# A change to a kernel

A Trainium2 kernel in Tile. Each change is traced through the code before it is run; then its result is given, and at the end why.

## The inputs

From the reference program:

~~~python
D_MODEL = 1024
BATCH = 1
SEQ = 512
DEPTH = 1
PLE_DIM = 256
D_POOL = 512
POOL_WINDOWS = (2, 4, 8, 16)
N_POOL_GROUPS = len(POOL_WINDOWS)
POOL_GROUP = D_POOL // N_POOL_GROUPS
D_ATTN = D_MODEL - D_POOL
N_HEADS = 8
HEAD_DIM = D_ATTN // N_HEADS
MOBA_BLOCK = 256
MOBA_TOPK = 3
Q_CHUNK = 32
NUM_BUCKETS = 32
MAX_DISTANCE = 128
D_FF = 2816
CONV_WIDTH = 3
EPS = 1e-6
D_IN = D_POOL + 3 * D_ATTN
kernel_name = "hybrid_pool_moba_convffn_block"
_drawn_inputs = setup_inputs
def setup_inputs(seed: int = 0) -> dict:
    key = jax.random.key(seed)
    ks = jax.random.split(key, 20)
    f32 = jnp.float32
    nrm = lambda k, shape, s: jax.random.normal(k, shape, f32) * s
    gain = lambda k: 1.0 + nrm(k, (DEPTH, D_MODEL), 0.05)
    return {
        "x": nrm(ks[0], (BATCH, SEQ, D_MODEL), 1.0),
        "p": nrm(ks[1], (DEPTH, BATCH, SEQ, PLE_DIM), 1.0),
        "rel_bias": nrm(ks[2], (NUM_BUCKETS, N_HEADS), 0.5),
        "g_mix_pre": gain(ks[3]),
        "g_mix_post": gain(ks[4]),
        "g_ffn_pre": gain(ks[5]),
        "g_ffn_post": gain(ks[6]),
        "w_in": nrm(ks[7], (DEPTH, D_MODEL, D_IN), D_MODEL ** -0.5),
        "w_pool": nrm(ks[8], (DEPTH, N_POOL_GROUPS, POOL_GROUP, POOL_GROUP), POOL_GROUP ** -0.5),
        "pool_scale": 1.0 + nrm(ks[9], (DEPTH, D_POOL), 0.1),
        "w_out": nrm(ks[10], (DEPTH, D_MODEL, D_MODEL), D_MODEL ** -0.5),
        "w_up": nrm(ks[11], (DEPTH, D_MODEL, 2 * D_FF), D_MODEL ** -0.5),
        "conv_w": nrm(ks[12], (DEPTH, CONV_WIDTH, D_FF), CONV_WIDTH ** -0.5),
        "conv_b": nrm(ks[13], (DEPTH, D_FF), 0.02),
        "w_down": nrm(ks[14], (DEPTH, D_FF, D_MODEL), D_FF ** -0.5),
        "w_ple": nrm(ks[15], (DEPTH, PLE_DIM, D_MODEL), PLE_DIM ** -0.5),
        "w_ple_gate": nrm(ks[16], (DEPTH, D_MODEL, D_MODEL), D_MODEL ** -0.5),
    }
def setup_inputs(seed=0):
    import zlib
    import numpy as np
    out = dict(_drawn_inputs(seed))
    spreads = {}
    factors = {'conv_b': 5.198}
    for name, (base, spread) in spreads.items():
        noise = np.random.default_rng([zlib.crc32(name.encode()), seed]).standard_normal(out[name].shape)
        drawn = base * np.exp(spread * noise) if base else spread * noise
        out[name] = __import__('jax').numpy.asarray(drawn.astype(out[name].dtype))
    for name, factor in factors.items():
        out[name] = (out[name] * factor).astype(out[name].dtype)
    return out
~~~

## The kernel

This version passes the check below.

~~~python
import math
from contextlib import ExitStack
import numpy as np
import concourse.bass as bass
import concourse.tile as tile
from concourse import mybir
from concourse._compat import with_exitstack
from concourse.masks import make_identity
F32 = mybir.dt.float32
F32R = mybir.dt.float32r
AF = mybir.ActivationFunctionType
ALU = mybir.AluOpType
PSUM = bass.MemoryType.PSUM
DRAM = bass.MemoryType.DRAM
P = 128
S = 512
D = 1024
NT = S // P
KD = D // P
PLE = 256
H = 8
DH = 64
FF = 2816
NF = FF // P
EPS = 1e-6
VW = 640
MASKED = 3.0e38
GELU_C = math.sqrt(2.0 / math.pi)
GELU_A = 0.044715
class _Weights:
    RAW, PAIRS = 2, 6
    def __init__(self, nc, pool):
        self.nc, self.pool = nc, pool
        self.chunks, self.raw, self.pairs = [], {}, {}
        self.loaded = self.split = self.used = 0
    def cols(self, w, col):
        self.chunks.append((w[:, col:col + 256].rearrange("(k p) c -> p k c", p=P), 2))
    def rows(self, w, k0, n, col, width):
        src = w[k0 * P:(k0 + n) * P, col:col + width]
        self.chunks.append((src.rearrange("(k p) c -> p k c", p=P), 1))
    def load(self, between=None):
        c = self.loaded
        src, _ = self.chunks[c]
        raw = self.pool.tile([P, 2048], F32, tag="raw", name=f"raw{c}", bufs=self.RAW)
        self.raw[c] = raw.rearrange("p (a b) -> p a b", a=src.shape[1])
        n = 2 if c < 2 else 1
        step = src.shape[1] // n
        for i in range(n):
            part = slice(i * step, (i + 1) * step)
            self.nc.sync.dma_start(self.raw[c][:, part, :], src[:, part, :])
            if between is not None:
                between(i)
        self.loaded += 1
    def ahead(self, n):
        while self.split < min(self.used + n, 2 * len(self.chunks)):
            c, s = divmod(self.split, 2)
            while self.loaded <= c:
                self.load()
            raw, axis = self.raw[c], self.chunks[c][1]
            half = raw.shape[axis] // 2
            part = slice(s * half, (s + 1) * half)
            view = raw[:, part, :] if axis == 1 else raw[:, :, part]
            pair = []
            for kind in "hl":
                t = self.pool.tile([P, 1024], F32R, tag="w" + kind, name=f"w{kind}{self.split}", bufs=self.PAIRS)
                pair.append(t.rearrange("p (a b) -> p a b", a=view.shape[1]))
            self.nc.scalar.copy(pair[0], view)
            self.nc.vector.tensor_sub(pair[1], view, pair[0].bitcast(F32))
            self.pairs[self.split] = pair
            self.split += 1
            if s == 1:
                del self.raw[c]
                while self.loaded < min(c + 1 + self.RAW, len(self.chunks)):
                    self.load()
    def take(self):
        self.ahead(1)
        self.used += 1
        return self.pairs.pop(self.used - 1)
@with_exitstack
def hybrid_layer(ctx, tc, x, p, rel_bias, g_mix_pre, g_mix_post, g_ffn_pre, g_ffn_post, w_in, w_pool,
                 pool_scale, w_out, w_up, conv_w, conv_b, w_down, w_ple, w_ple_gate, onehot, out):
    nc = tc.nc
    act, dve, pool, pe, sp = nc.scalar, nc.vector, nc.gpsimd, nc.tensor, nc.sync
    const = ctx.enter_context(tc.tile_pool(name="const", bufs=1))
    small = ctx.enter_context(tc.tile_pool(name="small", bufs=6))
    keep = ctx.enter_context(tc.tile_pool(name="keep", bufs=1))
    wts = ctx.enter_context(tc.tile_pool(name="wts", bufs=1))
    psum = ctx.enter_context(tc.tile_pool(name="psum", bufs=1, space=PSUM))
    dram = ctx.enter_context(tc.tile_pool(name="dram", bufs=1, space=DRAM))
    banks = {"mm": 2, "s": 3, "pt": 3}
    def bank(name, tag="mm"):
        return psum.tile([P, 512], F32, tag=tag, name=name, bufs=banks[tag])
    W = _Weights(nc, wts)
    for k0 in (0, 4):
        W.rows(w_in, k0, 4, 1536, 512)
    W.cols(w_in, 512)
    W.cols(w_in, 1024)
    W.cols(w_in, 0)
    W.cols(w_in, 768)
    W.cols(w_in, 1280)
    W.cols(w_in, 256)
    for n in range(2):
        for k0 in (0, 4):
            W.rows(w_out, k0, 4, 512 * n, 512)
    for fb in range(NF // 2):
        W.cols(w_up, 256 * fb)
        W.cols(w_up, FF + 256 * fb)
        if fb == 0:
            W.rows(w_ple, 0, 2, 0, D)
    for _ in range(2):
        for fb in range(NF // 2):
            W.rows(w_down, 2 * fb, 2, 0, D)
    for n in range(2):
        for k0 in (0, 4):
            W.rows(w_ple_gate, k0, 4, 512 * n, 512)
    def mm3(o, st, mv, first, last):
        pe.matmul(o, st[1], mv[0], start=first, stop=False)
        pe.matmul(o, st[0], mv[1], start=False, stop=False)
        pe.matmul(o, st[0], mv[0], start=False, stop=last)
    def split(pair, src):
        act.copy(pair[0], src)
        dve.tensor_sub(pair[1], src, pair[0].bitcast(F32))
    ident = const.tile([P, P], F32, name="ident")
    make_identity(nc, ident)
    cols = const.tile([P, 4 * NF + 4], F32, name="cols")
    cw = cols[:, :4 * NF].rearrange("p (w f) -> p w f", w=4)
    pscale = cols[:, 4 * NF:]
    mhalf = const.tile([P, 1], F32, name="mhalf")
    pool.memset(mhalf, -0.5)
    def gains(pl, g, name):
        t = pl.tile([P, D], F32, name=name)
        pool.dma_start(t, bass.AP(tensor=g.tensor, offset=g.offset, ap=[[0, P], [1, D]]))
        return t
    def mean_square(src, junk, name):
        ms = small.tile([P, 1], F32, tag="ms", name=name)
        act.activation(junk, src, AF.Square, scale=D ** -0.5, accum_out=ms)
        return ms
    def rstd_of(ms, name, add=EPS):
        r = small.tile([P, 1], F32, tag="rstd", name=name)
        pool.tensor_scalar(r, ms, add, None, op0=ALU.add)
        pool.tensor_tensor(out=r, in0=r, in1=mhalf, op=ALU.pow)
        return r
    hT = [keep.tile([P, NT, KD, P], F32R, name=f"hT{i}") for i in range(2)]
    def put_transposed(t, src, tag):
        for c in range(2):
            ps = bank(f"tr{t}_{c}", tag)
            for k in range(4):
                pe.transpose(ps[:, k * P:(k + 1) * P], src[:, (4 * c + k) * P:(4 * c + k + 1) * P], ident)
            split([q[:, t, 4 * c:4 * c + 4] for q in hT], ps.rearrange("p (k q) -> p k q", k=4))
    def h_moving(k, half=None):
        part = slice(0, NT) if half is None else slice(2 * half, 2 * half + 2)
        return [q[:, part, k, :] for q in hT]
    def h_stationary(t, k):
        return [q[:, t, k, :] for q in hT]
    def token_product(o, t, subs, ks, first, last, st):
        for k in ks:
            mm3(o, st(t, k), [q[:, k % 2, :] for q in subs[k // 2]], first and k == ks[0], last and k == ks[-1])
    ph1 = ExitStack()
    yt_pool = ph1.enter_context(tc.tile_pool(name="yt", bufs=1, side="right"))
    yT = [yt_pool.tile([P, KD, S], F32R, name=f"yT{i}") for i in range(2)]
    at = ExitStack()
    ap_ = at.enter_context(tc.tile_pool(name="attn", bufs=1, reuse_waits="tile"))
    V = ap_.tile([P, NT, H // 2, 2, 2, DH], F32R, name="V")
    early_ctx = ExitStack()
    early = early_ctx.enter_context(tc.tile_pool(name="early", bufs=1))
    ones = early.tile([1, P], F32, name="ones")
    pool.memset(ones, 1.0)
    g_row = early.tile([1, D], F32, name="g_row")
    xs = [early.tile([P, D], F32, name=f"xa{t}") for t in range(NT)]
    def load_x(t):
        sp.dma_start(xs[t], x[t * P:(t + 1) * P, :])
    sp.dma_start(g_row, bass.AP(tensor=g_mix_pre.tensor, offset=g_mix_pre.offset, ap=[[0, 1], [1, D]]))
    load_x(0)
    W.load(lambda i: load_x(1) if i == 1 else None)
    W.load(lambda i: load_x(2) if i == 1 else None)
    load_x(3)
    oh = early.tile([32, VW], F32, name="oh")
    pool.dma_start(oh, onehot)
    rb = early.tile([32, H], F32, name="rb")
    pool.dma_start(rb, rel_bias)
    W.load()
    rows = early.tile([4 * NF + 4, P], F32, name="rows")
    sp.dma_start(rows[:3 * NF], conv_w.rearrange("w (f p) -> (w f) p", p=P))
    sp.dma_start(rows[3 * NF:4 * NF], conv_b.rearrange("(f p) -> f p", p=P))
    sp.dma_start(rows[4 * NF:], pool_scale.rearrange("(g p) -> g p", p=P))
    idle = bank("idle", "mm")
    def busy(n):
        for _ in range(n):
            pe.transpose(idle[:, :P], ident, ident)
    busy(8)
    g_ps = [bank(f"g_pre{c}", "s") for c in range(2)]
    for c in range(2):
        pe.matmul(g_ps[c], ones, g_row[:, c * 512:(c + 1) * 512], start=True, stop=True)
    busy(5)
    hn = {}
    def first_norm(t):
        hn[t] = early.tile([P, D], F32, tag="hn", name=f"hn{t}", bufs=2)
        r = rstd_of(mean_square(xs[t], hn[t], f"msx{t}"), f"rx{t}")
        for c in range(2):
            part = slice(c * 512, (c + 1) * 512)
            dve.scalar_tensor_tensor(hn[t][:, part], xs[t][:, part], r, g_ps[c], op0=ALU.mult, op1=ALU.mult)
    vps = {}
    def keep_values(t):
        v = vps[t].rearrange("p (g e d) -> p g e d", e=2, d=DH)
        for e in range(2):
            split((V[:, t, :, e, e, :], V[:, t, :, e, 1 - e, :]), v[:, :, e, :])
    def value_part(t, ks, first, last):
        if first:
            vps[t] = bank(f"v{t}")
        token_product(vps[t], t, vsub, ks, first, last, h_stationary)
    vsub = []
    first_norm(0)
    W.ahead(1)
    put_transposed(0, hn[0], "pt")
    vb = early.tile([H, VW], F32, name="vb")
    vb_ps = [bank("vb0", "s"), bank("vb1", "pt")]
    for c in range(2):
        pe.matmul(vb_ps[c][:H, :VW // 2], rb, oh[:, c * VW // 2:(c + 1) * VW // 2], start=True, stop=True)
    W.ahead(2)
    first_norm(1)
    vsub += [W.take() for _ in range(2)]
    value_part(0, range(4), True, False)
    vsub += [W.take() for _ in range(2)]
    first_norm(2)
    put_transposed(1, hn[1], "pt")
    for c in range(2):
        act.mul(vb[:, c * VW // 2:(c + 1) * VW // 2], vb_ps[c][:H, :VW // 2], -1.0)
    pool.memset(vb[:, S:], MASKED)
    value_part(0, range(4, KD), False, True)
    first_norm(3)
    put_transposed(2, hn[2], "pt")
    keep_values(0)
    value_part(1, range(KD), True, True)
    scr = dram.tile([H, P, VW], F32, name="scr")
    sp.dma_start(scr, vb[:, None, :].to_broadcast([H, P, VW]))
    T = {}
    def load_bias(hp):
        T[hp] = ap_.tile([P, 2, S], F32, tag="T", name=f"T{hp}", bufs=2)
        sp.dma_start(T[hp], bass.AP(tensor=scr.tensor, offset=scr.offset + 2 * hp * P * VW + 127,
                                    ap=[[VW - 1, P], [P * VW, 2], [1, S]]))
    load_bias(0)
    load_bias(1)
    put_transposed(3, hn[3], "pt")
    ps = bank("rows", "pt")
    pe.transpose(ps[:, :4 * NF + 4], rows, ident[:4 * NF + 4, :4 * NF + 4])
    act.copy(cols, ps[:, :4 * NF + 4])
    W.ahead(2)
    keep_values(1)
    value_part(2, range(KD), True, True)
    keep_values(2)
    value_part(3, range(KD), True, True)
    keep_values(3)
    early_ctx.close()
    ap2 = at.enter_context(tc.tile_pool(name="attn2", bufs=1, reuse_waits="tile"))
    wpool = ap2.tile([P, S], F32, tag="t", name="wpool", bufs=1).rearrange("p (g d) -> p g d", g=4)
    sp.dma_start(wpool, w_pool.rearrange("g c d -> c g d"))
    wp = [ap2.tile([P, 4, P], F32R, name=f"wp{i}") for i in range(2)]
    inv_count = ap2.tile([P, 16], F32, name="inv_count")
    pool.iota(inv_count, pattern=[[1, 16]], base=1, channel_multiplier=0, allow_small_or_imprecise_dtypes=True)
    dve.reciprocal(inv_count, inv_count)
    ub = [ap2.tile([P, 16 + S], F32, name=f"u{i}") for i in range(3)]
    for u in ub:
        pool.memset(u[:, :16], 0.0)
    def project(name, tag="mm", n=3):
        w = W.take()
        ps = bank(name, tag)
        for k in range(KD):
            mm3(ps, [q[:, k, :] for q in w], h_moving(k), k == 0, k == KD - 1)
        W.ahead(n)
        return ps
    Q, KH, KL, L = {}, {}, {}, {}
    halves = (slice(0, DH), slice(DH, P))
    def query(hp):
        ps = project(f"q{hp}")
        for e in range(2):
            h, own = 2 * hp + e, halves[e]
            Q[h] = ap2.tile([P, S], F32R, tag=f"Q{e}", name=f"Q{h}", bufs=2)
            act.mul(Q[h][own, :], ps[own, :], -(DH ** -0.5))
            dve.scalar_tensor_tensor(Q[h][halves[1 - e], :], ps[own, :], -(DH ** -0.5), Q[h][own, :].bitcast(F32),
                                     op0=ALU.mult, op1=ALU.subtract)
    def key(hp):
        ps = project(f"k{hp}")
        KL[hp] = ap2.tile([P, S], F32R, tag="KL", name=f"KL{hp}", bufs=2)
        for e in range(2):
            h, own = 2 * hp + e, halves[e]
            KH[h] = ap2.tile([P, S], F32R, tag=f"KH{e}", name=f"KH{h}", bufs=2)
            act.copy(KH[h][own, :], ps[own, :])
            act.copy(KH[h][halves[1 - e], :], ps[own, :])
            dve.tensor_sub(KL[hp][own, :], ps[own, :], KH[h][own, :].bitcast(F32))
    place = {3: (0, 0, 768), 2: (1, 0, 384), 1: (2, 0, 128), 0: (2, 256, 0)}
    def scores(h):
        hp, e = divmod(h, 2)
        own = halves[e]
        bk = [bank(f"s{h}_{b}", "s") for b in range(3)]
        for i, (b, c, _) in place.items():
            q, n = slice(i * P, (i + 1) * P), max(i + 1, 2) * P
            pe.matmul(bk[b][:, c:c + n], Q[h][:, q], KH[h][:, :n], start=True, stop=False)
            pe.matmul(bk[b][:, c:c + n], Q[h][own, q], KL[hp][own, :n], start=False, stop=True)
        L[h] = ap2.tile([P, 1280], F32, tag="L", name=f"L{h}", bufs=1)
        m = small.tile([P, 12], F32, tag="m", name=f"m{h}", bufs=2)
        for i, (b, c, o) in place.items():
            n = (i + 1) * P
            l = L[h][:, o:o + n]
            dve.tensor_tensor_reduce(out=l, in0=bk[b][:, c:c + n], in1=T[hp][:, e, S - n:], scale=1.0, scalar=MASKED,
                                     op0=ALU.add, op1=ALU.min, accum_out=m[:, i:i + 1])
            act.activation(l, l, AF.Exp, bias=m[:, i:i + 1], scale=-1.0, accum_out=m[:, 4 + i:5 + i])
        if e and hp < 2:
            load_bias(hp + 2)
        dve.reciprocal(m[:, 8:], m[:, 4:8])
        for i, (b, c, o) in place.items():
            l = L[h][:, o:o + (i + 1) * P]
            dve.tensor_scalar_mul(l, l, m[:, 8 + i:9 + i])
    PT = [ap2.tile([P, 1408], F32R, name=f"PT{i}") for i in range(2)]
    pool.memset(ub[0], 0.0)
    for q in PT:
        act.copy(q[:, :P], ub[0][:, :P])
    groups = (((0, 0), (0, 1), (0, 2), (0, 3)), ((1, 1), (1, 2), (1, 3)), ((2, 2), (2, 3), (3, 3)))
    def transposes(h):
        at_ = P
        for b, blocks in enumerate(groups):
            ps = bank(f"pt{h}_{b}", "pt")
            for c, (j, i) in enumerate(blocks):
                o = place[i][2] + j * P
                pe.transpose(ps[:, c * P:(c + 1) * P], L[h][:, o:o + P], ident)
            n = len(blocks) * P
            split([q[:, at_:at_ + n] for q in PT], ps[:, :n])
            at_ += n
    def moving(q, j):
        if j < 3:
            o = (P, P + 512, P + 896)[j]
            return q[:, o:o + (NT - j) * P]
        return q.rearrange("p (a b) -> p a b", b=P)[:, 0::10, :]
    def values(h):
        hp, e = divmod(h, 2)
        ps = bank(f"o{h}")
        for j in range(NT):
            o = ps[:, min(j, 2) * P:]
            if j == 3:
                o = o.rearrange("p (a b) -> p a b", b=P)
            w = V[:, j, hp, e].rearrange("p a d -> p (a d)")
            for c in (1, 0):
                pe.matmul(o, w, moving(PT[c], j), start=j == 0 and c == 1, stop=j == NT - 1 and c == 0)
        rows = slice(e * DH, (e + 1) * DH)
        other = slice((1 - e) * DH, (2 - e) * DH)
        hi, lo = (q[rows, 4 + hp, :] for q in yT)
        t = ap2.tile([P, S], F32, tag="t", name=f"t{h}", bufs=1)
        act.copy(t[rows, :], ps[other, :])
        act.copy(hi, ps[rows, :])
        dve.tensor_sub(ps[rows, :], ps[rows, :], hi.bitcast(F32))
        dve.tensor_add(lo, ps[rows, :], t[rows, :])
    pooled = {}
    def pool_in(g):
        w = 2 << g
        ps = project(f"u{g}", n=4 if g == 3 else 3)
        act.copy(ub[0][:, 16:], ps)
        src = ub[0]
        for lvl in range(g + 1):
            nxt = ub[1 + lvl % 2]
            pool.tensor_tensor(out=nxt[:, 16:], in0=src[:, 16:], in1=src[:, 16 - (1 << lvl):16 + S - (1 << lvl)],
                               op=ALU.add)
            src = nxt
        pool.tensor_tensor(out=src[:, 16:16 + w], in0=src[:, 16:16 + w], in1=inv_count[:, :w], op=ALU.mult)
        pool.tensor_scalar(src[:, 16 + w:], src[:, 16 + w:], 1.0 / w, None, op0=ALU.mult)
        pooled[g] = ap2.tile([P, S], F32, tag="pd", name=f"pd{g}", bufs=1)
        pool.tensor_tensor(out=pooled[g], in0=src[:, 16:], in1=ub[0][:, 16:], op=ALU.subtract)
    def pool_mid(g):
        src = pooled[g]
        pooled[g] = [ap2.tile([P, S], F32R, tag=f"p{i}", name=f"p{i}_{g}", bufs=1) for i in range(2)]
        split(pooled[g], src)
    def pool_out(g, tag="mm"):
        mp = bank(f"mix{g}", tag)
        mm3(mp, [q[:, g, :] for q in wp], pooled[g], True, True)
        act.mul(yT[0][:, g, :], mp, pscale[:, g:g + 1])
        dve.scalar_tensor_tensor(yT[1][:, g, :], mp, pscale[:, g:g + 1], yT[0][:, g, :].bitcast(F32),
                                 op0=ALU.mult, op1=ALU.subtract)
    def y_stationary(t, k):
        return [q[:, k, t * P:(t + 1) * P] for q in yT]
    yb = {}
    part = (4, 5, 0, 1, 6)
    query(0)
    query(1)
    key(0)
    key(1)
    split(wp, wpool)
    scores(0)
    fills = {0: [lambda: pool_in(0)], 1: [lambda: pool_in(1)],
             2: [lambda: query(2), lambda: pool_out(0)],
             3: [lambda: query(3), lambda: key(2), lambda: pool_out(1)],
             4: [lambda: key(3)], 5: [lambda: pool_in(2)],
             6: [lambda: pool_in(3)]}
    after = {0: lambda: pool_mid(0), 1: lambda: pool_mid(1), 5: lambda: pool_mid(2)}
    wo = []
    def out_part(t, n, ks, first, last):
        if not wo:
            wo.extend(W.take() for _ in range(4))
        if first:
            yb[t, n] = bank(f"y{t}_{n}", "mm" if t == 0 else "s")
        token_product(yb[t, n], t, wo, ks, first, last, y_stationary)
    fills[7] = [lambda: out_part(0, 0, part, True, False)]
    for h in range(H):
        for f in fills[h]:
            f()
        if h:
            values(h - 1)
            if h - 1 in after:
                after[h - 1]()
        transposes(h)
        if h < H - 1:
            scores(h + 1)
    out_part(1, 0, part, True, False)
    pool_out(2, "pt")
    values(H - 1)
    pool_mid(3)
    out_part(2, 0, part, True, False)
    pool_out(3, "pt")
    out_part(3, 0, part, True, False)
    at.close()
    res = ctx.enter_context(tc.tile_pool(name="res", bufs=1, reuse_waits="tile"))
    X = [res.tile([P, D], F32, name=f"x{t}") for t in range(NT)]
    E = res.tile([P, NT, D], F32, name="ple")
    op_ = ph1.enter_context(tc.tile_pool(name="outp", bufs=1, side="right", reuse_waits="tile"))
    g_post = gains(op_, g_mix_post, "g_mix_post")
    g_pre = gains(op_, g_ffn_pre, "g_ffn_pre")
    for t in range(NT):
        pool.dma_start(X[t], x[t * P:(t + 1) * P, :])
    pT = [res.tile([P, 2, S], F32R, name=f"pT{i}") for i in range(2)]
    pin = op_.tile([P, NT, PLE], F32, name="pin")
    pool.dma_start(pin, p.rearrange("(t q) c -> q t c", q=P))
    ya = [op_.tile([P, D], F32, tag="ya", name=f"ya{t}", bufs=4) for t in range(NT)]
    s0 = []
    for t in range(NT):
        out_part(t, 0, (2, 3, 7), False, True)
        if t == NT - 1:
            wo = [W.take() for _ in range(4)]
            W.ahead(1)
        junk = op_.tile([P, D], F32, tag="hn", name=f"junk{t}", bufs=2)
        ms = mean_square(yb[t, 0], junk[:, :512], f"msy{t}_0")
        s = op_.tile([P, 1], F32, tag="s0", name=f"s0_{t}", bufs=NT)
        pool.tensor_scalar(s, ms, EPS, None, op0=ALU.add)
        s0.append(s)
        dve.tensor_mul(ya[t][:, :512], yb[t, 0], g_post[:, :512])
        if t < NT - 1:
            W.ahead(2)
    def second_norm(t, n=0):
        hn = op_.tile([P, D], F32, tag="hn", name=f"h2n{t}", bufs=2)
        ms = mean_square(yb[t, 1], hn[:, :512], f"msy{t}_1")
        dve.tensor_mul(ya[t][:, 512:], yb[t, 1], g_post[:, 512:])
        r = rstd_of(ms, f"ry{t}", s0[t])
        dve.scalar_tensor_tensor(X[t], ya[t], r, X[t], op0=ALU.mult, op1=ALU.add)
        if t:
            put_transposed(t - 1, h2[t - 1], "pt")
        ms = mean_square(X[t], hn, f"msh{t}")
        dve.tensor_mul(ya[t], X[t], g_pre)
        r = rstd_of(ms, f"rh{t}")
        W.ahead(n)
        dve.tensor_scalar_mul(hn, ya[t], r)
        h2.append(hn)
    h2 = []
    low, high = range(4), range(4, KD)
    first = []
    def up_half(i, half):
        w, ps = first[i]
        for k in range(KD):
            mm3(ps[:, half * 256:(half + 1) * 256], [q[:, k, :] for q in w], h_moving(k, half), k == 0, k == KD - 1)
    def up_part(i):
        first.append((W.take(), bank(f"up{i}", "mm" if i < 2 else "s")))
        up_half(i, 0)
    out_part(0, 1, range(KD), True, True)
    for k in range(2):
        ps = bank(f"trp{k}", "pt")
        for t in range(NT):
            pe.transpose(ps[:, t * P:(t + 1) * P], pin[:, t, k * P:(k + 1) * P], ident)
        split([q[:, k, :] for q in pT], ps)
    W.ahead(2)
    second_norm(0)
    out_part(1, 1, range(KD), True, True)
    out_part(2, 1, low, True, False)
    second_norm(1)
    out_part(2, 1, high, False, True)
    out_part(3, 1, low, True, False)
    second_norm(2)
    out_part(3, 1, high, False, True)
    W.ahead(3)
    up_part(0)
    second_norm(3, 3)
    up_part(1)
    up_part(2)
    put_transposed(3, h2[3], "pt")
    W.ahead(2)
    up_part(3)
    c_ = {}
    def gate_post(f, pg):
        c0 = cp.tile([P, S], F32, tag="c0", name=f"c0_{f}", bufs=3)
        act.activation(c0, pg, AF.Identity, bias=cw[:, 3, f:f + 1], scale=cw[:, 2, f:f + 1])
        dve.scalar_tensor_tensor(c0[:, 1:], pg[:, :S - 1], cw[:, 1, f:f + 1], c0[:, 1:], op0=ALU.mult, op1=ALU.add)
        dve.scalar_tensor_tensor(c0[:, 2:], pg[:, :S - 2], cw[:, 0, f:f + 1], c0[:, 2:], op0=ALU.mult, op1=ALU.add)
        c_[f] = c0
        return lambda: gelu(f)
    def gelu(f):
        c0 = c_[f]
        sq = cp.tile([P, S], F32, tag="sq", name=f"sq_{f}")
        act.square(sq, c0)
        dve.tensor_scalar(sq, sq, GELU_A * GELU_C, GELU_C, op0=ALU.mult, op1=ALU.add)
        dve.tensor_mul(sq, sq, c0)
        act.activation(sq, sq, AF.Tanh)
        dve.scalar_tensor_tensor(c0, sq, 1.0, c0, op0=ALU.add, op1=ALU.mult)
    def value_post(f, pv):
        dve.scalar_tensor_tensor(M[:, f, :], c_.pop(f), 0.5, pv, op0=ALU.mult, op1=ALU.mult)
    ph1.close()
    late = ExitStack()
    lp = late.enter_context(tc.tile_pool(name="late", bufs=1, reuse_waits="tile"))
    M = lp.tile([P, NF, S], F32, name="M")
    dn_ctx = ExitStack()
    dp = dn_ctx.enter_context(tc.tile_pool(name="down", bufs=2, side="right", reuse_waits="tile"))
    g_post = gains(dp, g_ffn_post, "g_ffn_post")
    m_ = {}
    def m_split(i):
        if i < 2 * NF and i not in m_:
            pair, f = divmod(i, NF)
            m_[i] = [dp.tile([P, 2 * P], F32R, tag=f"m{c}", name=f"m{c}_{i}", bufs=3) for c in "hl"]
            split(m_[i], M[:, f, 2 * pair * P:2 * (pair + 1) * P])
    cp_ctx = ExitStack()
    cp = cp_ctx.enter_context(tc.tile_pool(name="conv", bufs=2, side="right", reuse_waits="tile"))
    rest = lambda: None
    for i, (post, f) in enumerate(((gate_post, 0), (gate_post, 1), (value_post, 0), (value_post, 1))):
        up_half(i, 1)
        W.ahead(min(3 + i, 5))
        more = post(f, first[i][1])
        rest()
        rest = more or (lambda: None)
    we = [W.take() for _ in range(2)]
    def embedding(t, n):
        ps = bank(f"e{t}_{n}", "pt")
        for k in range(2):
            mm3(ps, [q[:, k, t * P:(t + 1) * P] for q in pT], [q[:, 0, n * 512:(n + 1) * 512] for q in we[k]],
                k == 0, k == 1)
        act.copy(E[:, t, n * 512:(n + 1) * 512], ps)
    tags = ("mm", "s", "mm", "s", "s")
    u = 0
    for fb in range(1, NF // 2):
        for post in (gate_post, value_post):
            for f in (2 * fb, 2 * fb + 1):
                ps = project(f"{post.__name__[:4]}{f}", tags[u % 5])
                rest()
                rest = post(f, ps) or (lambda: None)
                if f == NF - 1 and post is gate_post:
                    for c in range(3):
                        m_split(c)
                if u < 4:
                    embedding(u, 0)
                    embedding(u, 1)
                u += 1
    cp_ctx.close()
    zp = dn_ctx.enter_context(tc.tile_pool(name="down2", bufs=2, side="right", reuse_waits="tile"))
    def third_norm(t, acc):
        z = zp.tile([P, D], F32, tag="z", name=f"z{t}")
        ms = [mean_square(acc[n], z[:, n * 512:(n + 1) * 512], f"msd{t}_{n}") for n in range(2)]
        yield
        s = small.tile([P, 1], F32, tag="s1", name=f"s1_{t}")
        pool.tensor_scalar(s, ms[0], EPS, None, op0=ALU.add)
        r = rstd_of(ms[1], f"rd{t}", s)
        for n in range(2):
            dve.tensor_mul(z[:, n * 512:(n + 1) * 512], acc[n], g_post[:, n * 512:(n + 1) * 512])
            yield
        dve.scalar_tensor_tensor(X[t], z, r, X[t], op0=ALU.mult, op1=ALU.add)
        yield
        put_transposed(t, X[t], "mm" if t == 0 else "s")
        yield
    def steps(gens):
        for g in gens:
            yield from g
    todo = iter(())
    for pair in range(2):
        t0 = 2 * pair
        tg = ("mm", "mm", "s", "s") if pair == 0 else ("s", "pt", "pt", "pt")
        acc = [[bank(f"d{t0 + a}_{n}", tg[2 * a + n]) for n in range(2)] for a in range(2)]
        for f in range(NF):
            i = pair * NF + f
            for c in range(3):
                m_split(i + c)
            w = W.take()
            m = m_.pop(i)
            m_[i] = None
            for a in range(2):
                for n in range(2):
                    mm3(acc[a][n], [q[:, a * P:(a + 1) * P] for q in m], [q[:, 0, n * 512:(n + 1) * 512] for q in w],
                        f == 0, f == NF - 1)
            W.ahead(4)
            next(todo, None)
        todo = steps([third_norm(t0 + a, acc[a]) for a in range(2)])
    late.close()
    gp = dn_ctx.enter_context(tc.tile_pool(name="gatep", bufs=3, side="right", reuse_waits="tile"))
    def gate_out(t, c0, width, ps):
        cols = slice(c0, c0 + width)
        sg = gp.tile([P, width], F32, tag="sg", name=f"sg{t}_{c0}")
        act.activation(sg, ps, AF.Sigmoid)
        dve.tensor_mul(sg, sg, E[:, t, cols])
        dve.tensor_add(sg, sg, X[t][:, cols])
        sp.dma_start(out[t * P:(t + 1) * P, cols], sg)
    for _ in range(4):
        next(todo)
    wq = [W.take() for _ in range(4)]
    for n in range(2):
        for t in range(NT):
            if n and t == NT - 1:
                for c in range(0, 512, 256):
                    ps = bank(f"g{t}_{n}_{c}")
                    sub = [[q[:, :, c:c + 256] for q in w] for w in wq]
                    token_product(ps[:, c:c + 256], t, sub, range(KD), True, True, h_stationary)
                    gate_out(t, n * 512 + c, 256, ps[:, c:c + 256])
                continue
            ps = bank(f"g{t}_{n}")
            token_product(ps, t, wq, range(KD), True, True, h_stationary)
            if n == 0 and t < 2:
                next(todo)
                if t == 0:
                    for _ in range(4):
                        next(todo)
            if n == 0 and t == NT - 1:
                wq = [W.take() for _ in range(4)]
            elif n == 0 and t:
                W.ahead(2)
            gate_out(t, n * 512, 512, ps)
    dn_ctx.close()
def _bias_onehot():
    n = np.arange(S - 1, -1, -1)
    nf = np.maximum(n, 1).astype(np.float32)
    large = 16 + (np.log(nf / np.float32(16)) / np.float32(math.log(8.0)) * np.float32(16)).astype(np.int32)
    bucket = np.where(n < 16, n, np.minimum(large, 31))
    oh = np.zeros((32, VW), np.float32)
    oh[bucket, np.arange(S)] = 1.0
    return oh
_INS = ["x", "p", "rel_bias", "g_mix_pre", "g_mix_post", "g_ffn_pre", "g_ffn_post", "w_in", "w_pool",
        "pool_scale", "w_out", "w_up", "conv_w", "conv_b", "w_down", "w_ple", "w_ple_gate"]
_LEAD = {"x": 1, "p": 2, "rel_bias": 0}
def kernel(**inputs):
    import concourse.bacc as bacc
    from concourse.bass_utils import run_bass_kernel_spmd
    nc = bacc.Bacc("TRN2", target_bir_lowering=False, num_devices=1)
    arrays, args = {}, []
    def add(name, a):
        arrays[f"in_{name}"] = a
        args.append(nc.dram_tensor(f"in_{name}", a.shape, mybir.dt.from_np(a.dtype), kind="ExternalInput").ap())
    for name in _INS:
        a = np.ascontiguousarray(inputs[name])
        add(name, a.reshape(a.shape[_LEAD.get(name, 1):]))
    add("onehot", _bias_onehot())
    out = nc.dram_tensor("out", (S, D), F32, kind="ExternalOutput").ap()
    with tile.TileContext(nc) as tc:
        with tc.manual_schedule():
            hybrid_layer(tc, *args, out)
    r = run_bass_kernel_spmd(nc, [arrays], core_ids=[0])
    return r.results[0]["out"].reshape(1, S, D)
~~~

## The check

Each version is built for the chip and then run in the instruction-level simulator with its race detector on. The run must end, and the outputs must be finite and agree with the reference within bounds. A version can fail by a data race, a semaphore race, a deadlock, NaN or inf, wrong values, a read of memory that it has not written, or a refusal by the build. The simulator fills memory that was never written with NaN and refuses most reads of bytes that still belong to an earlier tile. Tile gives a tile its slot at its first write; tiles of one tag take their slots in the order in which the code first writes them, while other ready work may be reordered; a deadlock over slots is found when the kernel is built.

## Change 1, to the kernel above

~~~diff
--- before.py
+++ after.py
@@ -33,6 +33,7 @@
         self.nc, self.pool = nc, pool
         self.chunks, self.raw, self.pairs = [], {}, {}
         self.loaded = self.split = self.used = 0
+        self.pending = []
     def cols(self, w, col):
         self.chunks.append((w[:, col:col + 256].rearrange("(k p) c -> p k c", p=P), 2))
     def rows(self, w, k0, n, col, width):
@@ -51,7 +52,7 @@
             if between is not None:
                 between(i)
         self.loaded += 1
-    def ahead(self, n):
+    def ahead_hi(self, n):
         while self.split < min(self.used + n, 2 * len(self.chunks)):
             c, s = divmod(self.split, 2)
             while self.loaded <= c:
@@ -65,13 +66,20 @@
                 t = self.pool.tile([P, 1024], F32R, tag="w" + kind, name=f"w{kind}{self.split}", bufs=self.PAIRS)
                 pair.append(t.rearrange("p (a b) -> p a b", a=view.shape[1]))
             self.nc.scalar.copy(pair[0], view)
+            self.pairs[self.split] = pair
+            self.pending.append((c, s, view, pair))
+            self.split += 1
+    def ahead_lo(self):
+        for c, s, view, pair in self.pending:
             self.nc.vector.tensor_sub(pair[1], view, pair[0].bitcast(F32))
-            self.pairs[self.split] = pair
-            self.split += 1
             if s == 1:
                 del self.raw[c]
                 while self.loaded < min(c + 1 + self.RAW, len(self.chunks)):
                     self.load()
+        self.pending = []
+    def ahead(self, n):
+        self.ahead_hi(n)
+        self.ahead_lo()
     def take(self):
         self.ahead(1)
         self.used += 1
@@ -203,7 +211,9 @@
     def keep_values(t):
         v = vps[t].rearrange("p (g e d) -> p g e d", e=2, d=DH)
         for e in range(2):
-            split((V[:, t, :, e, e, :], V[:, t, :, e, 1 - e, :]), v[:, :, e, :])
+            act.copy(V[:, t, :, e, e, :], v[:, :, e, :])
+        for e in range(2):
+            dve.tensor_sub(V[:, t, :, e, 1 - e, :], v[:, :, e, :], V[:, t, :, e, e, :].bitcast(F32))
     def value_part(t, ks, first, last):
         if first:
             vps[t] = bank(f"v{t}")
@@ -261,12 +271,17 @@
     ub = [ap2.tile([P, 16 + S], F32, name=f"u{i}") for i in range(3)]
     for u in ub:
         pool.memset(u[:, :16], 0.0)
-    def project(name, tag="mm", n=3):
+    norms = []
+    def finish_norm():
+        while norms:
+            norms.pop()()
+    def project(name, tag="mm", n=2):
         w = W.take()
         ps = bank(name, tag)
         for k in range(KD):
             mm3(ps, [q[:, k, :] for q in w], h_moving(k), k == 0, k == KD - 1)
         W.ahead(n)
+        finish_norm()
         return ps
     Q, KH, KL, L = {}, {}, {}, {}
     halves = (slice(0, DH), slice(DH, P))
@@ -276,6 +291,8 @@
             h, own = 2 * hp + e, halves[e]
             Q[h] = ap2.tile([P, S], F32R, tag=f"Q{e}", name=f"Q{h}", bufs=2)
             act.mul(Q[h][own, :], ps[own, :], -(DH ** -0.5))
+        for e in range(2):
+            h, own = 2 * hp + e, halves[e]
             dve.scalar_tensor_tensor(Q[h][halves[1 - e], :], ps[own, :], -(DH ** -0.5), Q[h][own, :].bitcast(F32),
                                      op0=ALU.mult, op1=ALU.subtract)
     def key(hp):
@@ -286,9 +303,11 @@
             KH[h] = ap2.tile([P, S], F32R, tag=f"KH{e}", name=f"KH{h}", bufs=2)
             act.copy(KH[h][own, :], ps[own, :])
             act.copy(KH[h][halves[1 - e], :], ps[own, :])
+        for e in range(2):
+            h, own = 2 * hp + e, halves[e]
             dve.tensor_sub(KL[hp][own, :], ps[own, :], KH[h][own, :].bitcast(F32))
     place = {3: (0, 0, 768), 2: (1, 0, 384), 1: (2, 0, 128), 0: (2, 256, 0)}
-    def scores(h):
+    def scores(h, n=0):
         hp, e = divmod(h, 2)
         own = halves[e]
         bk = [bank(f"s{h}_{b}", "s") for b in range(3)]
@@ -297,6 +316,7 @@
             pe.matmul(bk[b][:, c:c + n], Q[h][:, q], KH[h][:, :n], start=True, stop=False)
             pe.matmul(bk[b][:, c:c + n], Q[h][own, q], KL[hp][own, :n], start=False, stop=True)
         L[h] = ap2.tile([P, 1280], F32, tag="L", name=f"L{h}", bufs=1)
+        W.ahead_hi(n)
         m = small.tile([P, 12], F32, tag="m", name=f"m{h}", bufs=2)
         for i, (b, c, o) in place.items():
             n = (i + 1) * P
@@ -306,10 +326,13 @@
             act.activation(l, l, AF.Exp, bias=m[:, i:i + 1], scale=-1.0, accum_out=m[:, 4 + i:5 + i])
         if e and hp < 2:
             load_bias(hp + 2)
-        dve.reciprocal(m[:, 8:], m[:, 4:8])
-        for i, (b, c, o) in place.items():
-            l = L[h][:, o:o + (i + 1) * P]
-            dve.tensor_scalar_mul(l, l, m[:, 8 + i:9 + i])
+        W.ahead_lo()
+        def norm():
+            dve.reciprocal(m[:, 8:], m[:, 4:8])
+            for i, (b, c, o) in place.items():
+                l = L[h][:, o:o + (i + 1) * P]
+                dve.tensor_scalar_mul(l, l, m[:, 8 + i:9 + i])
+        norms.append(norm)
     PT = [ap2.tile([P, 1408], F32R, name=f"PT{i}") for i in range(2)]
     pool.memset(ub[0], 0.0)
     for q in PT:
@@ -351,7 +374,7 @@
     pooled = {}
     def pool_in(g):
         w = 2 << g
-        ps = project(f"u{g}", n=4 if g == 3 else 3)
+        ps = project(f"u{g}", n=4 if g == 3 else 2)
         act.copy(ub[0][:, 16:], ps)
         src = ub[0]
         for lvl in range(g + 1):
@@ -396,7 +419,7 @@
         if first:
             yb[t, n] = bank(f"y{t}_{n}", "mm" if t == 0 else "s")
         token_product(yb[t, n], t, wo, ks, first, last, y_stationary)
-    fills[7] = [lambda: out_part(0, 0, part, True, False)]
+    fills[7] = [lambda: out_part(0, 0, part, True, False), finish_norm]
     for h in range(H):
         for f in fills[h]:
             f()
@@ -406,7 +429,7 @@
                 after[h - 1]()
         transposes(h)
         if h < H - 1:
-            scores(h + 1)
+            scores(h + 1, 3)
     out_part(1, 0, part, True, False)
     pool_out(2, "pt")
     values(H - 1)
@@ -540,7 +563,7 @@
     for fb in range(1, NF // 2):
         for post in (gate_post, value_post):
             for f in (2 * fb, 2 * fb + 1):
-                ps = project(f"{post.__name__[:4]}{f}", tags[u % 5])
+                ps = project(f"{post.__name__[:4]}{f}", tags[u % 5], 3)
                 rest()
                 rest = post(f, ps) or (lambda: None)
                 if f == NF - 1 and post is gate_post:
@@ -564,7 +587,7 @@
             yield
         dve.scalar_tensor_tensor(X[t], z, r, X[t], op0=ALU.mult, op1=ALU.add)
         yield
-        put_transposed(t, X[t], "mm" if t == 0 else "s")
+        put_transposed(t, X[t], "mm" if t < 2 else "s")
         yield
     def steps(gens):
         for g in gens:
~~~

### Trace

1. The diff, hunk by hunk.
 - `__init__` gains the list `self.pending`.
 - `ahead` is cut into `ahead_hi` (raw loads, ScalarE copies into tag `wh`) and `ahead_lo` (VectorE subtractions into tag `wl`, `del self.raw[c]`, further loads). Slots: `raw` 2, `wh` 6, `wl` 6.
 - `keep_values`: two copies, then two subtractions, on `V` and the `v{t}` bank.
 - `project`: default n falls from 3 to 2, and `finish_norm()` follows `W.ahead(n)`.
 - `query`, `key`: ScalarE writes grouped ahead of VectorE writes, tags `Q0/Q1`, `KH0/KH1`, `KL`.
 - `scores(h, n=0)`: `W.ahead_hi(n)` before the softmax, `W.ahead_lo()` after it, and the normalisation of `L[h]` deferred into `norms`.
 - `pool_in`: n is 2 instead of 3, except g == 3.
 - `fills[7]` gains `finish_norm`; the loop calls `scores(h + 1, 3)`.
 - The up-projection passes 3 explicitly.
 - `put_transposed` for t == 1 uses tag `mm` instead of `s`.

2. Halving `ahead`. Could a matmul read a `wl` tile before its subtraction is written? `take` calls `self.ahead(1)`, and `ahead` always ends with `self.ahead_lo()`, which empties `pending`. Every popped pair therefore has its low half written. The `view` kept in `pending` also survives `del self.raw[c]`, since it was formed earlier.

3. `keep_values`, `query`, `key`. Each subtraction reads a high half that an earlier line wrote: `act.copy(V[:, t, :, e, e, :], ...)`, `act.mul(Q[h][own, :], ...)`, `act.copy(KH[h][own, :], ...)`. In `query` and `key`, `h, own` are recomputed in the second loop. Bank and tile are the same as before, so these regroupings carry no unwritten read.

4. Counts up to the first `scores`. Chunks 0 and 1 give subs 0-3, taken into `vsub`, so used = 4. `W.ahead(2)` brings split to 6. With n=2:
 - `query(0)`: used 5, split 7.
 - `query(1)`: used 6, split 8.
 - `key(0)`: used 7, split 9.
 - `key(1)`: used 8, split 10.
 Loads follow each second half. Sub 9 closes chunk 4 and brings `loaded` to 7, so chunks 5 and 6 own the two `raw` slots. The six `wh` slots belong to subs 4-9, and subs 4-7 have been consumed by matmuls already issued.

5. What value reaches `W.ahead_hi(n)`? The parameter is `n=0` for `scores(0)` and 3 later. Between the `def` line and the call stands the matmul loop, whose body begins `q, n = slice(i * P, (i + 1) * P), max(i + 1, 2) * P`. That assigns the same local name. `place` iterates i = 3, 2, 1, 0, giving n = 512, 384, 256, 256. On leaving the loop n is 256 whatever was passed. The call is therefore `W.ahead_hi(256)`, already in `scores(0)`.

6. How far does the loop run? The chunk list has 2 + 6 + 4 + 22 + 1 + 22 + 4 = 61 entries, hence 122 subs. The bound is `min(8 + 256, 122)` = 122. So `scores(0)` issues ScalarE copies for subs 10 to 121, with loads of chunks 7 to 60 by `while self.loaded <= c: self.load()`, before its four `Exp` activations.

7. Is that only early work that trickles through? By hand:
 - Subs 10-13 need the `wh` slots of subs 4-7, free once the projections end. Their raw data, chunks 5 and 6, is loaded.
 - Chunk 7 needs chunk 5's raw slot, released after the low subtractions of subs 10 and 11. Those sit in `W.ahead_lo()`, behind the four `tensor_tensor_reduce` on VectorE. The reductions need scores and `T[0]`, not the exponentials, so that path can advance.
 - Sub 14 needs the slot of sub 8, read by `pool_in(0)`. Those matmuls follow `scores(0)` on TensorE with both halves ready, so this may advance too.
 - Sub 15 needs the slot of sub 9, taken in `pool_in(1)`, which is `fills[1]`.

8. Sub 15 closes a loop. On TensorE, `fills[1]` comes after `transposes(0)` and the matmuls of `scores(1)`. `transposes(0)` reads `L[0]` after `norm`. `norm` needs `m[:, 4:8]`, which the four `act.activation(l, l, AF.Exp, ...)` of `scores(0)` write. Those activations stand on ScalarE behind the copy of sub 15. The chain is: copy 15 waits for matmuls of sub 9, these for `transposes(0)`, these for the norm, this for the exponentials, these for copy 15. The Trainium skill states that the ScalarE queue is strict FIFO; if the written order is kept, no later activation overtakes the waiting copy.

9. Could the scheduler place the exponentials first? The kernel is traced under `with tc.manual_schedule():`; its body is not printed, and its name points to the written order being kept. VectorE shows the same blockage: `W.ahead_lo()` queues 112 subtractions before `norm(0)`, and that of sub 15 needs copy 15. The sync queue is a third: the loads of chunks 7 to 60 are written before `load_bias(2)`, while late chunks need matmuls far past `scores(4)`, which reads `T[2]`. With written order, all three queues stop.

10. Correction to the count in step 4's spirit: a cap of 3 would have reached only sub 10 in `scores(0)` and lived within six slots. The written code has no such cap, since the argument is overwritten.

11. Deferred norm, otherwise. Is it run before `transposes(h)` for each h? Fills 0-6 each contain a `project` call, whose last act is `finish_norm()`; `fills[7]` names it. The closure has its own `m` and `h`, and its loop rebinds only its own `i, b, c, o` and `l`. That ordering holds.

12. `put_transposed` with `mm` for t == 1. During the second down pair the accumulators use `s` and `pt`. The `mm` banks held `d0_0` and `d0_1`, which `third_norm(0)` reads before the transposes of X[0]; t == 1 comes after. The two banks rotate without a conflict over slots.

13. Weighing. The regrouped copies, the deferred norm and the changed bank hold. The overwritten `n` turns a three-sub prefetch into a request for all remaining weights through six slots, in front of the exponentials those slots depend on. In written order the cycle is certain at sub 15 in the first head; no value is computed wrongly before it. The doubt left is how far the builder may reorder ScalarE work. The forecast is a deadlock over slots, most likely found when the kernel is built.

Verdict before the run: it deadlocks (chance of passing: 4 in 100).

### Result

The version deadlocked.

~~~text
DeadlockException: Deadlock detected!
Tile wh15_594 (needed by I-596, InstTensorCopy from kernel.py::68) is waiting for a slot of tag 'wh' of pool 'wts' (bufs=6); all of that tag's slots are held by wh10_577, wh11_580, wh12_583, wh13_586, wh14_591, wh9_548.
Tile raw9_605 (needed by I-606, InstDMACopy from kernel.py::51) is waiting for a slot of tag 'raw' of pool 'wts' (bufs=2); all of that tag's slots are held by raw7_589, raw8_597.
If the tiles on a line above must be live at the same time, raise bufs= for their tag or give some of them another tag.
  line 672, in kernel: with tile.TileContext(nc) as tc:
~~~

## Trying a fix

Steps 5 to 8 found it. `wh15_594` is step 8's copy of sub 15; its six holders are subs 9 to 14. `raw9_605` is chunk 9, stalled behind chunks 7 and 8. The repair must keep the prefetch count from the matmul loop's `n`.

~~~diff
--- before.py
+++ after.py
@@ -308,5 +308,5 @@
             dve.tensor_sub(KL[hp][own, :], ps[own, :], KH[h][own, :].bitcast(F32))
     place = {3: (0, 0, 768), 2: (1, 0, 384), 1: (2, 0, 128), 0: (2, 256, 0)}
-    def scores(h, n=0):
+    def scores(h, lead=0):
         hp, e = divmod(h, 2)
         own = halves[e]
@@ -317,5 +317,5 @@
             pe.matmul(bk[b][:, c:c + n], Q[h][own, q], KL[hp][own, :n], start=False, stop=True)
         L[h] = ap2.tile([P, 1280], F32, tag="L", name=f"L{h}", bufs=1)
-        W.ahead_hi(n)
+        W.ahead_hi(lead)
         m = small.tile([P, 12], F32, tag="m", name=f"m{h}", bufs=2)
         for i, (b, c, o) in place.items():
~~~

`lead` is never rebound, so `scores(0)` prefetches nothing and later calls add at most one sub: 11, 12, 13, 15, 16, 17, then none. Each sub reuses the slot of a sub six earlier, whose matmuls were already issued, and its raw chunk has been loaded. `out_part` still takes subs 16 to 19 from a split of 20. The remaining risk is the `mm` bank for t == 1, whose rotation looks sound. Chance of passing: 92 in 100.

The patched version passed the check.

The patched version passed, so the overwritten count was the only fault that stopped the build; it was not run on a chip. The patch cures the fault and gives up nothing of the change: the prefetch of 3 now takes effect as passed. The pass covers the deferred norm, the regrouped copies and the `mm` bank only together; no run tested one alone. `project` and `second_norm` use their `n` without rebinding it, so neither needs mending.

## Why change 1 failed

A Python parameter is an ordinary local name, so any assignment to it before its use, in a loop or not, replaces what the caller passed. Before the change, `scores` took no count and asked for no weights, so its `n` was only a width; `project` used its own `n` unchanged, and each request stayed within the six slots.

On a chip. The build stops while the instructions are being ordered, so no program exists and nothing reaches a chip.

The trace in hindsight. The forecast was right, by the true cause. Step 5 decided it, and steps 7 and 8 named the sub at which it stops. Step 9 left open how far the builder reorders; the deadlock settles that reordering did not save this version, though the step's reading of `manual_schedule` rests on its name. Step 10 holds as a conditional: with used = 8 and split = 10, a cap of 3 reaches only sub 10, although `scores(0)` is passed the default of 0. The counts in step 6 of 61 chunks and 122 subs recount correctly. The pass of the patched version agrees with steps 11 and 12.

To carry over. When a diff adds a parameter to an existing function, check whether any line between the `def` line and the new use assigns the same local name, and count the slots the resulting value asks for.
